# A change to a kernel

A Trainium2 kernel in Tile. Each change is traced through the code before it is run; then its result is given, and at the end why.

## The inputs

From the reference program:

~~~python
D_MODEL = 2048
BATCH = 1
SEQ = 512
DEPTH = 1
DEC_BATCH = 8
DEC_SEQ = 4
PAST_LEN = 4096
PAGE_SIZE = 128
D_MIX = D_MODEL
W_A = D_MIX // 2
W_B = D_MIX - W_A
HGRN_EXPAND = 128
H_A = W_A // HGRN_EXPAND
DK = HGRN_EXPAND
DV = W_A // H_A
CONV_W = 3
N_META = 16
CHUNK = 64
EPS = 1e-6
F_FLOOR = 1e-30
SPLITS = (W_A, W_A, W_A, W_A, W_B, W_B, W_B, W_B)
D_IN = sum(SPLITS)
kernel_name = "hymba_hgrn2_shortconv_decode_step"
_drawn_inputs = setup_inputs
def setup_inputs(seed: int = 0) -> dict:
    key = jax.random.key(seed)
    ks = jax.random.split(key, 12)
    f32 = jnp.float32
    return {
        "x_prompt": jax.random.normal(ks[0], (BATCH, SEQ, D_MODEL), f32),
        "x_sample": jax.random.normal(ks[1], (DEC_BATCH, DEC_SEQ, D_MODEL), f32),
        "state_hgrn": 0.5 * jax.random.normal(ks[2], (DEPTH, DEC_BATCH, H_A, DK, DV), f32),
        "state_conv": jax.random.normal(ks[3], (DEPTH, DEC_BATCH, CONV_W - 1, W_B), f32),
        "meta_tokens": jax.random.normal(ks[4], (N_META, D_MODEL), f32),
        "w_in": jax.random.normal(ks[5], (DEPTH, D_MODEL, D_IN), f32) * D_MODEL ** -0.5,
        "conv_w": jax.random.normal(ks[6], (DEPTH, CONV_W, W_B), f32) * CONV_W ** -0.5,
        "lb_param": 0.5 * jax.random.normal(ks[7], (DEPTH, H_A * DK), f32),
        "hgrn_norm_w": 1.0 + 0.02 * jax.random.normal(ks[8], (DEPTH, DV), f32),
        "w_out": jax.random.normal(ks[9], (DEPTH, D_MIX, D_MODEL), f32) * D_MIX ** -0.5,
        "pre_norm_w": 1.0 + 0.02 * jax.random.normal(ks[10], (DEPTH, D_MODEL), f32),
        "post_norm_w": 1.0 + 0.02 * jax.random.normal(ks[11], (DEPTH, D_MODEL), f32),
    }
def setup_inputs(seed=0):
    import zlib
    import numpy as np
    out = dict(_drawn_inputs(seed))
    spreads = {}
    factors = {}
    for name, (base, spread) in spreads.items():
        noise = np.random.default_rng([zlib.crc32(name.encode()), seed]).standard_normal(out[name].shape)
        drawn = base * np.exp(spread * noise) if base else spread * noise
        out[name] = __import__('jax').numpy.asarray(drawn.astype(out[name].dtype))
    for name, factor in factors.items():
        out[name] = (out[name] * factor).astype(out[name].dtype)
    return out
~~~

## The kernel

This version passes the check below. Parts that the changes do not touch are left out, as marked.

~~~python
from contextlib import ExitStack
import concourse.bass as bass
import concourse.tile as tile
from concourse import mybir
from concourse.masks import make_identity
from concourse._compat import with_exitstack
F32 = mybir.dt.float32
F32R = mybir.dt.float32r
F16 = mybir.dt.float16
BF16 = mybir.dt.bfloat16
I32 = mybir.dt.int32
U8 = mybir.dt.uint8
# ... lines 13 to 16 left out
P = 128
D = 2048
KT = D // P
SEQ = 512
NM = 16
NB = 8
TS = 4
NS = NB * TS
H = 8
LS = NM
L0 = NM + NS
TOK = NM + NS + SEQ
NOUT = NS + SEQ
W = SEQ // 2
MS = SEQ
EPS = 1e-6
FLOOR = 1e-30
KC = 8
TH = TOK // 2
LEVELS = (1, 2, 4, 8, 16, 32, 64)
KI = (0, 2, 1, 3)
# ... lines 38 to 43 stand in the diff
class _InOrder:
    def __init__(self, tc, eng):
        self.tc, self.eng = tc, eng
    def __getattr__(self, name):
        op = getattr(self.eng, name)
        return lambda *a, **k: self.tc.keep_in_program_order(op(*a, **k))
@with_exitstack
def hymba_kernel(
    ctx: ExitStack,
    tc: tile.TileContext,
    x_prompt, x_sample, state_hgrn, state_conv, meta_tokens, w_in, conv_w, lb_param,
    hgrn_norm_w, w_out, pre_norm_w, post_norm_w, masks, bmask,
    y_prompt, y_sample, ns_hgrn_p, ns_conv_p, ns_hgrn_s, ns_conv_s,
):
    nc = tc.nc
    V, A, G, T = (_InOrder(tc, e) for e in (nc.vector, nc.scalar, nc.gpsimd, nc.tensor))
    const = ctx.enter_context(tc.tile_pool(name="const", bufs=1))
    wpool = ctx.enter_context(tc.tile_pool(name="wpool", bufs=1))
    mixp = ctx.enter_context(tc.tile_pool(name="mixp", bufs=1))
    ps_mm = ctx.enter_context(tc.tile_pool(name="ps_mm", bufs=3, space=PSUM))
    mid = ExitStack()
    ps_lv = mid.enter_context(tc.tile_pool(name="ps_lv", bufs=2, space=PSUM))
    ps_o = mid.enter_context(tc.tile_pool(name="ps_o", bufs=1, space=PSUM))
    ps_tr = mid.enter_context(tc.tile_pool(name="ps_tr", bufs=2, space=PSUM))
    xin = ExitStack()
    xpool = xin.enter_context(tc.tile_pool(name="xpool", bufs=1, side="right"))
    XN = ("b11", "b21", "b22", "t1", "t2", "t3", "t4")
    xo = {n: xpool.tile([P, 2, KC, TH], F16, name=f"x_{n}") for n in XN}
    big = mixp.tile([P, KT * TOK], F32, name="big")
    bf = big.rearrange("p (h k t) -> p h k t", h=2, k=KT)
    flat = big[:, 0:KT * NOUT]
    spare = big[:, KT * NOUT:KT * TOK]
    mixf = flat.rearrange("p (e t) -> p e t", e=KT)
    att = ExitStack()
    awide = att.enter_context(tc.tile_pool(name="awide", bufs=1))
    b12 = [awide.tile([P, KC, TH], F16, name=f"b12_{i}", tag=t) for i, t in enumerate(("s0", "vbd"))]
    def xop(n):
        if n == "b12":
            return b12
        return [xo[n][:, i] for i in range(2)]
    pre = ExitStack()
    xr = pre.enter_context(tc.tile_pool(name="xr", bufs=1))
    xs = xr.tile([48, D], F32, name="xs")
    xp = [xr.tile([P, D], F32, name=f"xp{i}") for i in range(4)]
    ident = const.tile([P, P], F32, name="ident")
    make_identity(nc, ident)
    turned = xr.tile([L0, 72], F32, name="turned")
    for a, hf in enumerate((1, 0, 1)):
# ... lines 92 to 94 left out
    epst = const.tile([P, 1], F32, name="epst")
    V.memset(epst, EPS)
    mask = const.tile([P, 8, W], U8, name="mask")
    bm = const.tile([3 * NS, NB], F32, name="bm")
    cst = const.tile([P, 8, 18], F32, name="cst")
# ... lines 100 to 104 left out
    units = [(g * 1024 + i * P) for i in range(H) for pr in PAIRS for g in pr[0:2]]
    NP = len(units) // 2
    raws = {}
    ws = {}
    sws = {}
    wts = {}
    def wide(t):
# ... lines 112 to 119 stand in the diff
        raws[p, key] = raw
    def load_pair(p):
        if p < NP:
            for key in ("11", "21", "22", "12"):
                load_w(p, key)
        elif p < NP + 4:
            load_to(2 * (p - NP) + 2)
    nld = npr = 0
    def load_to(n):
# ... lines 129 to 135 stand in the diff
                raws.setdefault(nld, []).append(raw)
            nld += 1
    def prep_to(n):
        nonlocal npr
        load_to(n)
# ... lines 141 to 148 stand in the diff
            raws.pop(npr)
            npr += 1
    nc.scalar.dma_start(xs[0:NM], meta_tokens)
    nc.scalar.dma_start(xs[NM:L0], x_sample.rearrange("b t d -> (b t) d"))
    nc.sync.dma_start(wpr, pre_norm_w[0].rearrange("(r c) -> r c", c=P))
    nc.sync.dma_start(xp[0], x_prompt[0, 0:P])
# ... lines 155 to 165 left out
    par = const.tile([P, P], F32, name="par")
    wpre = par[:, 0:16]
    lb = par[:, 32:40]
    oml = par[:, 40:48]
# ... lines 170 to 172 left out
    A.activation(par[:, 127:128], epst, AF.Sqrt)
    warm = ps_mm.tile([P, SEQ], F32, name="warm", tag="mm")
    def keep_busy(n, at=ident):
        for _ in range(n):
            T.matmul(warm[:, 0:P], at, ident, start=True, stop=True)
    pt = ps_o.tile([P, SEQ], F32, name="pt_pre", tag="o")
    def cw(j, c):
        return par[:, 64 + j * 8 + c:64 + j * 8 + c + 1]
    ssp = xr.tile([P, 5, 2], F32, name="ssp")
    rst = xr.tile([P, 3, 5], F32, name="rst")
    onesb = const.tile([P, P], BF16, name="onesb")
    ones = xr.tile([P, P], F32, name="ones")
    ones_r = const.tile([P, P], F32R, name="ones_r")
    V.memset(ones, 1.0)
    V.tensor_copy(ones_r, ones)
    V.tensor_copy(onesb, ones)
    V.memset(ssp, 1.0)
    junk = wpool.tile([P, KC * P], BF16, name="junk")
    junk1 = xo["t3"].rearrange("p h k t -> p (h k t)")[:, 0:KC * P].bitcast(BF16)
    junk2 = xo["t4"].rearrange("p h k t -> p (h k t)")[:, 0:KC * P].bitcast(BF16)
    def power(dst, src, magic):
        V.tensor_scalar(dst.bitcast(I32), src.bitcast(I32), 1, None, op0=ALU.logical_shift_right)
        V.tensor_scalar(dst.bitcast(I32), dst.bitcast(I32), -1.0, magic, op0=ALU.mult, op1=ALU.add)
        V.tensor_scalar(dst.bitcast(I32), dst.bitcast(I32), EXP, None, op0=ALU.bitwise_and)
    def scale_of_tokens():
        t = par[:, 116:117]
        T.transpose(pt[:, 0:16], wpr, ident[0:16, 0:16])
        V.tensor_copy(wpre, pt[:, 0:16])
        V.tensor_reduce(t, wpre, axis=AX.X, op=ALU.max, apply_absolute_value=True)
        V.tensor_tensor(t, t, t, op=ALU.mult)
        T.transpose(pt[0:1, 128:256], t, ident)
        m = par[0:1, 117:118]
        V.tensor_reduce(m, pt[0:1, 128:256], axis=AX.X, op=ALU.max)
        T.matmul(pt[:, 256:257], ones[0:1, :], m, start=True, stop=True)
        power(sxk[:, 0:1], pt[:, 256:257], float(0x5F3759DF + (8 << 23)))
# ... lines 208 to 214 stand in the diff
    def scale_of_weights(p, cols=(0, 4), tag="tr"):
        t = sws[p]
        sb = wpool.tile([P, 1], BF16, name=f"sb_{p}_{cols[0]}", tag="sb", bufs=3)
        sc = wpool.tile([P, 3], F32, name=f"sc_{p}_{cols[0]}", tag="sc", bufs=4)
        V.tensor_reduce(sc[:, 0:1], t[:, cols[0]:cols[1]], axis=AX.X, op=ALU.add)
        V.tensor_copy(sb, sc[:, 0:1])
        pool = {"tr": ps_tr, "lv": ps_lv}[tag]
        ps = pool.tile([P, SEQ], F32, name=f"pss_{p}_{cols[0]}", tag=tag)
        T.matmul(ps[:, 0:1], onesb, sb, start=True, stop=True)
        power(sc[:, 0:1], ps[:, 0:1], MAGIC)
        V.tensor_scalar(sc[:, 1:2].bitcast(I32), sc[:, 0:1].bitcast(I32), -1.0, sxk[:, 1:2], op0=ALU.mult, op1=ALU.add)
# ... lines 226 to 274 stand in the diff
    def finish_side():
        while side["gen"] is not None:
            if next(side["gen"], 0) == 0:
                side["gen"] = None
    def tick():
        side["n"] += 1
        if side["gen"] is not None and side["n"] % side["every"] == 0:
            if next(side["gen"], 0) == 0:
                side["gen"] = None
    def mmk(o, w, x, k, off, first, last, onto=False):
        xh, xl = (t[:, k, off:TH] for t in x)
        T.matmul(o, w[:, 0, k, :], xh, start=first, stop=False, skip_group_check=onto)
        T.matmul(o, w[:, 0, k, :], xl, start=False, stop=False, skip_group_check=onto)
        T.matmul(o, w[:, 1, k, :], xh, start=False, stop=last, skip_group_check=onto)
    def mmtile(name, off):
        return ps_mm.tile([P, SEQ], F32, name=name, tag="mm")[:, 0:TH - off]
# ... lines 291 to 302 stand in the diff
            V.scalar_tensor_tensor(dst, o, c[:, 2:3], add, op0=ALU.mult, op1=ALU.subtract)
# ... lines 304 to 320 stand in the diff
                    sink(i, hf, o, None)
            for key in ("11", "12", "21", "22"):
                ws.pop((p, key))
            return
        aa = mmtile(f"ma{p}", off)
        cc = mmtile(f"mc{p}", off)
        dd = mmtile(f"md{p}", off)
        m1, q, t = (ev.tile([P, TH], F32, name=f"{t}_{p}", tag=t)[:, 0:n] for t in ("e1", "e2", "e3"))
        plan = (
            ("11", "b11", aa, True, lambda: put(p, 0, m1, aa)),
            ("s1", "t1", cc, True, lambda: put(p, 0, t, cc)),
            ("s2", "t2", aa, False, lambda: put(p, 0, q, aa)),
            ("12", "b21", dd, True, lambda: sink(0, 0, dd, m1)),
            ("s3", "t3", aa, False, lambda: sink(1, 1, aa, t)),
            ("s4", "b22", cc, False, lambda: sink(0, 1, cc, q)),
# ... lines 336 to 342 stand in the diff
    def norm_x(x, n, i):
        s0, z, r = rst[:n, 0, i:i + 1], rst[:n, 1, i:i + 1], rst[:n, 2, i:i + 1]
        A.activation(junk1[:n], x[:, 0:D // 2], AF.Square, accum_out=ssp[:n, i, 0:1])
        V.scalar_tensor_tensor(junk2[:n], x[:, D // 2:D], 1.0, x[:, D // 2:D], op0=ALU.mult,
                               op1=ALU.mult, accum_out=ssp[:n, i, 1:2])
        V.tensor_tensor(s0, ssp[:n, i, 0:1], ssp[:n, i, 1:2], op=ALU.add)
        A.activation(r, s0, AF.Sqrt, bias=epst[0:n], scale=1.0 / D)
        V.tensor_scalar(z, s0, -0.5 / D, -0.5 * EPS, op0=ALU.mult, op1=ALU.add)
        V.reciprocal(r, r)
        V.scalar_tensor_tensor(z, r, z, r, op0=ALU.mult, op1=ALU.mult)
        V.scalar_tensor_tensor(r, z, 1.5, r, op0=ALU.add, op1=ALU.mult)
        for c in range(2):
            c = slice(c * D // 2, (c + 1) * D // 2)
            (G if i > 2 else V).tensor_scalar(x[:, c], x[:, c], r, None, op0=ALU.mult)
    def turn_x(hf, k):
        pool, tag = ((ps_tr, "tr"), (ps_lv, "lv"))[k % 2]
        ps = pool.tile([P, SEQ], F32, name=f"xt{hf}_{k}", tag=tag)
        ks = slice(k * P, (k + 1) * P)
        T.transpose(ps[:, 0:48], xs[:, ks], turned[:, 24 * hf:24 * hf + 48])
        for b in range(2):
            T.transpose(ps[:, 48 + b * P:48 + (b + 1) * P], xp[2 * hf + b][:, ks], ident)
        A.activation(bf[:, hf, k, :], ps[:, 24:24 + TH], AF.Copy, scale=wsc[:, k:k + 1])
        if k % 2:
            n = f"b{1 + k // KC}{1 + hf}"
            kk = slice((k - 1) % KC, (k - 1) % KC + 2)
            h, l = xop(n)
            G.tensor_copy(h[:, kk], bf[:, hf, k - 1:k + 1])
            V.tensor_tensor(l[:, kk], bf[:, hf, k - 1:k + 1], h[:, kk], op=ALU.subtract)
    def t_steps():
        b11, b21, b12_, b22 = (bf[:, hf, KC * j:KC * j + KC] for hf in range(2) for j in range(2))
        def do(n, dst, a, b, op, eng, sign, c):
            c = slice(4 * c, 4 * c + 4)
            d = dst[:, c].rearrange("p k t -> p (k t)")
            h, l = (t[:, c].rearrange("p k t -> p (k t)") for t in xop(n))
            eng.tensor_tensor(d, a[:, c].rearrange("p k t -> p (k t)"), b[:, c].rearrange("p k t -> p (k t)"), op=op)
            A.activation(h, d, AF.Copy, scale=sign)
            V.scalar_tensor_tensor(l, d, sign, h, op0=ALU.mult, op1=ALU.subtract)
        for args in (("t1", b11, b11, b12_, ALU.subtract, G, 1.0), ("t3", b12_, b22, b12_, ALU.subtract, G, 1.0),
                     ("t2", b22, b22, b11, ALU.add, V, -1.0), ("t4", b21, b22, b21, ALU.subtract, V, 1.0)):
            for c in range(2):
                yield lambda args=args, c=c: do(*args, c)
    scale_of_tokens()
    norm_x(xs, 48, 0)
    norm_x(xp[0], P, 1)
    squares(0, ("11",))
    norm_x(xp[1], P, 2)
    squares(0, ("12",))
    keep_busy(4, raws[0, "12"][:, 0, :])
# ... lines 391 to 397 stand in the diff
        xn = f"b{1 + k // KC}{1 + hf}"
        mmk(o, ws[0, f"{a}{1 + k // KC}"], xop(xn), k % KC, 0, k == 0, k == KT - 1)
    LAG = 4
    def second(j):
        if j < 2:
            squares(0, (("21",), ("22",))[j])
        elif j == 2:
# ... lines 405 to 414 stand in the diff
        11: lambda: second(3),
        14: lambda: second(4),
    }
    for k in range(KT + LAG):
        if k < KT:
# ... lines 420 to 429 left out
    maskf = wpool.tile([P, 8, P], F32, name="maskf", tag="raw", bufs=6)
    scr = wpool.tile([NB * 2, 1024], F32, name="scr", tag="raw", bufs=6)
    nc.sync.dma_start(maskf, masks)
    nc.sync.dma_start(scr, state_conv[0].rearrange("b j c -> (b j) c"))
    load_pair(2)
    steps1 = prep_steps(1)
# ... lines 436 to 442 stand in the diff
    V, A, G, T = nc.vector, nc.scalar, nc.gpsimd, nc.tensor
    lbm = const.tile([P, 8], F32, name="lbm")
    lbe = const.tile([P, 8], F32, name="lbe")
    V.tensor_tensor(lbm, lb, lb, op=ALU.max)
    V.tensor_tensor(lbm, lb, lbm, op=ALU.subtract)
    A.activation(lbe, lbm, AF.Sigmoid)
    A.activation(lbm, lbm, AF.Sigmoid, scale=-1.0)
    V.reciprocal(lbm, lbm)
    V.tensor_tensor(lbe, lbe, lbm, op=ALU.mult)
    V.reciprocal(lbm, lbe)
    V.tensor_tensor(lbe, lbe, lbm, op=ALU.mult)
    V.tensor_tensor(lb, lbe, lbe, op=ALU.subtract)
    V.tensor_scalar(oml, lb, -1.0, 1.0, op0=ALU.mult, op1=ALU.add)
    V.tensor_copy(mask[:, :, 0:P], maskf)
    V.tensor_copy(mask[:, :, P:W], maskf)
    cbuf = const.tile([P, 8, 16], F32, name="cbuf")
# ... lines 459 to 465 left out
    ev = xin.enter_context(tc.tile_pool(name="ev", bufs=1, side="right"))
    work = att.enter_context(tc.tile_pool(name="work", bufs=1))
# ... lines 468 to 475 left out
    A.activation(q_m, ident[:, 0:1].to_broadcast([P, 320]), AF.Copy, scale=0.0)
# ... lines 477 to 480 left out
    def tl(name, n, bufs=1, p=P, dt=F32, pool=None):
        return (pool or work).tile([p, n], dt, name=name, tag=name, bufs=bufs)
# ... lines 483 to 487 left out
    def spread(t, n, m):
        return t.rearrange("p two (n o) -> p n two o", o=1).to_broadcast([P, n, 2, m])
    def sequence(t, hf, off, ms, q_order=False):
        e, od = (W, 0) if q_order else (0, W)
        n = 3 if off == 0 else 2
        m = t[:, ms:ms + 16 * n].rearrange("p (g h r) -> p g h r", h=2, r=8)[:, :, hf, :]
        r = t[:, od + P * hf:od + P * hf + P]
        yield m, slice(0, 8 * n), 8
        yield t[:, e + P * hf:e + P * hf + P], slice(8 * n, 8 * n + P), None
        yield r[:, ::-1], slice(8 * n + P, 8 * n + 2 * P), None
    def put_sequence(p, i, t, hf, off, ms, o, add, q_order=False):
        for d, c, r in sequence(t, hf, off, ms, q_order):
# ... lines 500 to 502 left out
            put(p, i, d, cut(o), cut(add) if add is not None else None)
    def two(t):
        return t.rearrange("p (h t) -> p h t", h=2)
    def head(h, p0, first=None):
        f = tl("f", 640)
        vt = tl("vt", 624)
        def fi(i, hf, o, add):
            put_sequence(p0, i, (f, vt)[i], hf, 0, MS, o, add)
        if first:
            fi(0, 0, first[0], None)
            fi(1, 0, first[1], None)
            o = mmtile("mm0_3", 0)
            for k in range(KT):
                if k % 4 == 0:
                    next(steps1)()
                plain(o, "2", 1, k)
                if k == 2:
                    fi(0, 1, first[2], None)
            for key in ("11", "12", "21", "22"):
                ws.pop((0, key))
# ... lines 523 to 525 left out
        A.copy(
            vt[:, MS + L0:624].rearrange("p (r t) -> p r t", r=2),
            vt[:, MS + NM:MS + L0].rearrange("p (o t) -> p o t", o=1).to_broadcast([P, 2, NS]),
# ... lines 529 to 531 left out
        def qz(i, hf, o, add):
            nonlocal q
            if i == 0:
                if q is None:
# ... lines 536 to 538 left out
            else:
                put(p0 + 1, i, two(g)[:, hf], o, add)
                zs = ev.tile([P, TH - 8], F32, name="zs", tag="xt")
                A.activation(zs, two(g)[:, hf], AF.Sigmoid)
                V.tensor_tensor(two(g)[:, hf], two(g)[:, hf], zs, op=ALU.mult)
        pair(p0 + 1, 8, qz, t_steps() if first else ())
        kb = tl("kb", 640)
        fu, ku = f[:, 0:MS + L0], kb[:, 0:MS + L0]
        A.activation(ku, fu, AF.Sigmoid, scale=-1.0)
# ... lines 548 to 558 stand in the diff
        v = tl("v", SEQ)
        A.copy(v, vps)
        yield
        vps2 = ps_tr.tile([P, SEQ], F32, name="vps2", tag="tr")
        T.transpose(vps2[0:NM, 0:P], vt[:, MS:MS + NM], ident)
        T.transpose(vps2[0:3 * NS, P:2 * P], vt[:, MS + NM:624], ident)
        vm, vs = spare[0:NM, 0:P], spare[0:NS, P:2 * P]
        vh = tl("vh", P, p=3 * NS, dt=F32R)
        A.copy(vm, vps2[0:NM, 0:P])
        A.copy(vs, vps2[0:NS, P:2 * P])
        A.copy(vh, vps2[0:3 * NS, P:2 * P])
        V.tensor_tensor(vh[NS:2 * NS], vps2[NS:2 * NS, P:2 * P], vh[NS:2 * NS].bitcast(F32),
                        op=ALU.subtract)
        def sums(a, b, n, shaped, tag):
            pd = work.tile([P, n], F32, name="pd", tag=tag, bufs=2 if tag == "kc" else 1)
            hl = awide.tile([P, NB * P], F32R, name="vbd", tag="vbd")
            hi, lo = hl[:, 0:n], hl[:, n:2 * n]
            V.tensor_tensor(shaped(pd), a, b, op=ALU.mult)
            A.copy(hi, pd)
            V.tensor_tensor(lo, pd, hi.bitcast(F32), op=ALU.subtract)
            yield
            ps = ps_lv.tile([P, SEQ], F32, name="lv0", tag="lv")
            T.matmul(ps[:, 0:n], ones_r, hi, start=True, stop=False)
            T.matmul(ps[:, 0:n], ones_r, lo, start=False, stop=True)
            return ps
        def level_s(li, m):
            pss = ps_tr.tile([P, SEQ], F32, name="lvs", tag="tr")[0:NS, 0:NS]
            T.matmul(pss, kb[:, MS + NM:MS + L0], q[:, MS:MS + NS], start=True, stop=True)
# ... lines 587 to 594 left out
        ps = yield from sums(swap(kb)[:, ::-1, :], swap(q), SEQ, swap, "kt")
        V.copy_predicated(
            a_t[:, 0:SEQ].rearrange("p (r c) -> p r c", c=P),
            mask[:, 0, 0:P].rearrange("p (o c) -> p o c", o=1).to_broadcast([P, 4, P]),
            ps.rearrange("p (r c) -> p r c", c=P),
# ... lines 600 to 609 left out
        def split_states(r):
            hl = awide.tile([P, NB * P], F32R, name="vbd", tag="vbd")
            src = s0[:, 4 * r:4 * r + 4, :].rearrange("p b v -> p (b v)")
            A.copy(hl[:, 0:SEQ], src)
            V.tensor_tensor(hl[:, SEQ:2 * SEQ], src, hl[:, 0:SEQ].bitcast(F32), op=ALU.subtract)
            s0r.append(hl)
        def old_states(r):
            hl = s0r[r]
            ps = ps_tr.tile([P, SEQ], F32, name="pss", tag="tr")
            for i in range(2):
                c = (2 * r + i) * 2 * NS
                hi, lo = (hl[:, a + i * W:a + (i + 1) * W] for a in (0, SEQ))
                if i:
                    T.matmul(ps[0:NS, 0:W], q_m[:, c:c + NS], lo, start=False, stop=False)
                T.matmul(ps[0:2 * NS, 0:W], q_m[:, c:c + 2 * NS], hi, start=(i == 0), stop=(i == 1))
                if i == 0:
                    T.matmul(ps[0:NS, 0:W], q_m[:, c:c + NS], lo, start=False, stop=False)
            for i in range(2):
                o = ps[0:2 * NS, i * P:(i + 1) * P]
# ... lines 629 to 634 left out
        for li, m in enumerate(LEVELS):
            n = W // (2 * m)
            if m == 1:
                ps = yield from sums(pairs(kb, 1)[:, :, ::-1, :], pairs(q, 1), W, lambda t: halves(t, 1), "kc")
            else:
                kc = tl("kc", W, bufs=2)
                A.copy(halves(kc, m), pairs(kb, m))
                yield
                ps = ps_lv.tile([P, SEQ], F32, name="lv", tag="lv")
                for j in range(2):
                    T.matmul(ps[:, j * P:(j + 1) * P], kc[:, j * P:(j + 1) * P],
# ... lines 646 to 648 left out
            V.copy_predicated(pairs(a_t, m), halves(mask[:, li + 1, :], m), halves(ps[:, 0:W], m))
# ... lines 650 to 656 left out
            V.tensor_tensor(pairs(kb, m), pairs(kb, m), spread(pk, n, m), op=ALU.mult)
            V.tensor_tensor(pairs(q, m), pairs(q, m), spread(pq, n, m), op=ALU.mult)
            if m <= 8:
                e = MS + (L0 if m <= 2 else NM)
                kv = halves(kb[:, MS:e], m)[:, :, 0, :]
                pv = pm[:, MS // m:e // m].rearrange("p (n two) -> p n two", two=2)
                V.tensor_tensor(kv, kv, pv[:, :, 1:2].to_broadcast([P, (e - MS) // (2 * m), m]), op=ALU.mult)
            if m <= 2:
                qv = halves(q[:, MS:MS + NS], m)[:, :, 1, :]
                pv = pm[:, (MS + NM) // m:(MS + L0) // m].rearrange("p (n two) -> p n two", two=2)
                V.tensor_tensor(qv, qv, pv[:, :, 0:1].to_broadcast([P, NS // (2 * m), m]), op=ALU.mult)
# ... lines 668 to 670 left out
            if 2 * m == TS:
                V.tensor_copy(
                    kbs.rearrange("p (r t) -> p r t", r=3),
                    kb[:, MS + NM:MS + L0].rearrange("p (o t) -> p o t", o=1).to_broadcast([P, 3, NS]),
# ... lines 675 to 678 left out
                V.tensor_tensor(ql, qs, qh.bitcast(F32), op=ALU.subtract)
# ... lines 680 to 682 left out
        yield
        kps = ps_tr.tile([P, SEQ], F32, name="kps", tag="tr")
        for j in range(4):
            T.transpose(kps[:, j * P:(j + 1) * P], kb[:, j * P:(j + 1) * P], ident)
        kt = tl("kt", SEQ)
        A.copy(kt, kps)
        kps2 = ps_tr.tile([P, SEQ], F32, name="kps2", tag="tr")
        T.transpose(kps2[0:NM, 0:P], kb[:, MS:MS + NM], ident)
# ... lines 691 to 693 left out
        A.copy(ktm, kps2[0:NM, 0:P])
        A.copy(kh, kps2[0:3 * NS, P:2 * P])
        V.tensor_tensor(kh[2 * NS:3 * NS], kps2[2 * NS:3 * NS, P:2 * P],
                        kh[2 * NS:3 * NS].bitcast(F32), op=ALU.subtract)
        st = work.tile([P, 5, P], F32, name="st", tag="st", bufs=1)
        yield
        dm = ps_tr.tile([P, SEQ], F32, name="dm", tag="tr")
        T.matmul(dm[:, 0:P], ktm, vm, start=True, stop=True)
        V.tensor_copy(st[:, 0, :], dm[:, 0:P])
        ds = ps_tr.tile([P, SEQ], F32, name="ds", tag="tr")
        for j in range(4):
            c = slice(j * P, (j + 1) * P)
            T.matmul(ds[:, c], kt[:, c], v[:, c], start=True, stop=True)
        for j in range(4):
# ... lines 708 to 714 stand in the diff
            c = slice(j * P, (j + 1) * P)
            cq = slice(QI[j] * P, (QI[j] + 1) * P)
            T.matmul(po[:, c], a_t[:, cq], v[:, KI[j] * P:(KI[j] + 1) * P], start=True, stop=False)
            T.matmul(po[:, c], q[:, cq], st[:, j, :], start=False, stop=True)
        sq = work.tile([P, 640], F32, name="sq", tag="kt")
        A.activation(sq[:, 0:SEQ], po, AF.Square)
        yield
        pso = ps_tr.tile([P, SEQ], F32, name="pso", tag="tr")
        po_s = pso[0:NS, 0:P]
        T.matmul(po_s, as_t, vs, start=True, stop=False)
        T.matmul(po_s, fold, sel, start=False, stop=True)
        A.activation(sq[0:NS, SEQ:640], po_s, AF.Square)
        V.tensor_reduce(ssq[:, 0:4], sq[:, 0:SEQ].rearrange("p (j v) -> p j v", v=P),
                        axis=mybir.AxisListType.X, op=ALU.add)
        V.tensor_reduce(ssq[0:NS, 4:5], sq[0:NS, SEQ:640], axis=mybir.AxisListType.X, op=ALU.add)
# ... lines 730 to 732 left out
        V.tensor_scalar(u.bitcast(I32), z.bitcast(I32), 1, None, op0=ALU.logical_shift_right)
        V.tensor_scalar(r.bitcast(I32), u.bitcast(I32), -1.0, float(0x5F3759DF), op0=ALU.mult, op1=ALU.add)
        for _ in range(3):
# ... lines 736 to 738 left out
        V.tensor_tensor(
            sq[:, 0:SEQ].rearrange("p (j v) -> p j v", v=P), po.rearrange("p (j v) -> p j v", v=P),
            r[:, 0:4].rearrange("p (j o) -> p j o", o=1).to_broadcast([P, 4, P]), op=ALU.mult,
        )
        V.tensor_scalar(sq[0:NS, SEQ:640], po_s, r[0:NS, 4:5], None, op0=ALU.mult)
        V.tensor_tensor(s0, s0, p4.rearrange("p (b o) -> p b o", o=1).to_broadcast([P, NB, P]),
                        op=ALU.mult)
        vbd = awide.tile([P, NB * P], F32R, name="vbd", tag="vbd")[0:3 * NS]
        V.tensor_tensor(
            vbd.rearrange("p (b v) -> p b v", b=NB),
            vh.bitcast(F32).rearrange("p (o v) -> p o v", o=1).to_broadcast([3 * NS, NB, P]),
            bm.rearrange("p (b o) -> p b o", o=1).to_broadcast([3 * NS, NB, P]), op=ALU.mult,
        )
        for i in range(2):
            yield
            dss = ps_tr.tile([P, SEQ], F32, name="dss", tag="tr")
# ... lines 755 to 761 stand in the diff
        for j in range(4):
            T.transpose(mps[:, j * P:(j + 1) * P], sq[:, j * P:(j + 1) * P], ident)
        def quad(t):
            return t.rearrange("p (j two c) -> p j two c", two=2, c=P)
        for tw in range(2):
            src = quad(mps)[:, :, tw, ::-1] if tw else quad(mps)[:, :, tw, :]
            V.scalar_tensor_tensor(quad(mixf[:, h, NS:NOUT])[:, :, tw, :], src, hnw,
                                   two(g)[:, :, 16 + tw * P:16 + (tw + 1) * P], op0=ALU.mult, op1=ALU.mult)
        yield
        mps2 = ps_tr.tile([P, SEQ], F32, name="mps2", tag="tr")
        T.transpose(mps2[:, 0:NS], sq[0:NS, SEQ:640], ident[0:NS, 0:NS])
        def groups(t):
            return t.rearrange("p (g h r) -> p g h r", h=2, r=8)
        for hf in range(2):
            V.scalar_tensor_tensor(groups(mixf[:, h, 0:NS])[:, :, hf], groups(mps2[:, 0:NS])[:, :, hf], hnw,
                                   g[:, hf * (TH - 8):hf * (TH - 8) + 16].rearrange("p (g r) -> p g r", r=8),
                                   op0=ALU.mult, op1=ALU.mult)
    def conv(c, p0):
        cs = tl("cs", 2 * (TH - 6), pool=ev)
        xt = tl("xt", 2 * (TH - 6), pool=ev)
        u = tl("u", SEQ + 2, pool=ev)
        us = ev.tile([P, NB, 6], F32, name="us", tag="us", bufs=1)
# ... lines 784 to 799 left out
        y = tl("y", NOUT, pool=ev)
        ym = tl("ym", NS, pool=ev)
        yp = two(y)[:, :, 16:]
        ysm = ym.rearrange("p (b t) -> p b t", t=TS)
        for j in range(3):
# ... lines 805 to 811 stand in the diff
                V.scalar_tensor_tensor(ysm, ssrc, cw(j, c), ysm, op0=ALU.mult, op1=ALU.add)
        for hf in range(2):
            V.tensor_copy(two(y)[:, hf, 0:16].rearrange("p (g r) -> p g r", r=8),
                          ym.rearrange("p (g h r) -> p g h r", h=2, r=8)[:, :, hf, :])
        V.tensor_copy(cst[:, c, 0:2], u[:, SEQ:SEQ + 2])
        V.tensor_copy(cst[:, c, 2:18].rearrange("p (b j) -> p b j", j=2), us[:, :, 4:6])
        gz = ev.tile([P, NOUT], F32, name="gz", tag="cs")
        def bz(i, hf, o, add):
            yh, gh = two(y)[:, hf], two(gz)[:, hf]
            if i == 0 and add is None:
                V.scalar_tensor_tensor(yh, o, scs[p0 + 1][0][:, 1:2], yh, op0=ALU.mult, op1=ALU.mult)
            elif i == 0:
                t = ev.tile([P, TH - 8], F32, name="bg", tag="xt")
                put(p0 + 1, i, t, o, add)
                V.tensor_tensor(yh, yh, t, op=ALU.mult)
            else:
                put(p0 + 1, i, gh, o, add)
                zs = ev.tile([P, TH - 8], F32, name="zs", tag="xt")
                A.activation(zs, gh, AF.Sigmoid)
# ... lines 831 to 837 left out
    for i in range(H):
# ... lines 839 to 843 left out
    ps_x = ctx.enter_context(tc.tile_pool(name="ps_x", bufs=4, space=PSUM))
    ps_y = ctx.enter_context(tc.tile_pool(name="ps_y", bufs=1, space=PSUM))
    opa = ctx.enter_context(tc.tile_pool(name="opa", bufs=1))
    mh = [opa.tile([P, NOUT], F32R, name=f"mh{e}") for e in range(EARLY)]
    ml = [opa.tile([P, NOUT], F32R, name=f"ml{e}") for e in range(EARLY)]
    def split(e):
        A.copy(mh[e], mixf[:, e, :])
        V.tensor_tensor(ml[e], mixf[:, e, :], mh[e].bitcast(F32), op=ALU.subtract)
# ... lines 852 to 854 left out
    op = ctx.enter_context(tc.tile_pool(name="op", bufs=1, side="right"))
# ... lines 856 to 859 left out
    cso = op.tile([18, SEQ], F32, name="cso", tag="wpo", bufs=2)
    cso2 = op.tile([18, SEQ], F32, name="cso2", tag="wpo", bufs=2)
    def conv_state(i, t):
        pc = ps_y.tile([P, SEQ], F32, name="pc", tag="y")
        for c in range(4):
            T.transpose(pc[0:18, c * P:(c + 1) * P], cst[:, 4 * i + c, :], ident)
        A.copy(t, pc[0:18, :])
# ... lines 867 to 873 stand in the diff
        if i:
            return flat[:, (i - 1) * D + c.start:(i - 1) * D + c.stop]
        j, d = divmod(c.start, D // 2)
        return yts[j][:, d:d + c.stop - c.start]
    ROWS_A = (1, 2, 0)
    SA = NS + W
    ND = D // W
# ... lines 881 to 884 left out
    def load_res(i):
        a, b = RT[i]
        t = op.tile([P, D], F32, name="xres", tag="xres", bufs=4)
# ... lines 888 to 893 left out
    def load_wpo(g):
        wpo = op.tile([P, SEQ], F32, name="wpo", tag="wpo", bufs=2)
        nc.gpsimd.dma_start(wpo, post_norm_w[:, g * SEQ:(g + 1) * SEQ].to_broadcast([P, SEQ]))
        wpos[g] = wpo
    def steps(dp, c, late):
        for k in range(4):
            wh, wl = wts[n0 + 2 * dp + c // 2][c % 2]
            yield 4 * c + k, wide(wh)[:, k, :], wide(wl)[:, k, :]
            if late and later and (k == 3 or dp == ND - 1 and (k > 0 or c > 0)):
                fn, *args = later.pop(0)
                fn(*args)
    def feat(o, dp, c, d):
        s_ = slice(d * P, (d + 1) * P)
        for e, wh, wl in steps(dp, c, d):
            T.matmul(o, wh[:, s_], mh[e][:, 0:SA], start=(e == 0), stop=False)
            T.matmul(o, wh[:, s_], ml[e][:, 0:SA], start=False, stop=False)
            T.matmul(o, wl[:, s_], mh[e][:, 0:SA], start=False, stop=(e == KT - 1))
    def toks(o, dp, c, t):
        s_ = slice(SA + t * P, SA + (t + 1) * P)
        for e, wh, wl in steps(dp, c, True):
            T.matmul(o, mh[e][:, s_], wh, start=(e == 0), stop=False)
            T.matmul(o, mh[e][:, s_], wl, start=False, stop=False)
            T.matmul(o, ml[e][:, s_], wh, start=False, stop=(e == KT - 1))
    def take_feat(o):
        yT = op.tile([P, SA], F32, name="yT", tag="yT", bufs=4)
        A.copy(yT, o)
        yTs.append(yT)
    def take(o, dp, i):
        n = RT[i][1] - RT[i][0]
        ys = yt_of(i, slice(dp * W, (dp + 1) * W))
        jk = op.tile([P, W], F32, name="jk", tag="jk", bufs=2)
        A.activation(jk[0:n], o, AF.Square, accum_out=acc[0:n, i, dp:dp + 1])
# ... lines 926 to 928 left out
    def turn_y(i, dp, ts, where=(ps_y, "y")):
# ... lines 930 to 932 left out
        for k, yT in enumerate(ts):
# ... lines 934 to 937 left out
    def turn(dp, *where):
        ts = list(yTs)
# ... lines 940 to 945 left out
    def load_res0():
        for c in (0, D // 2):
            t = wpool.tile([P, KC, P], F32, name="xres0", tag="raw", bufs=6).rearrange("p k e -> p (k e)")[0:NS]
            nc.gpsimd.dma_start(t, x_sample.rearrange("b t d -> (b t) d")[:, c:c + D // 2])
            xs0.append(t)
    def most():
        V.tensor_reduce(fin[:, 0, :], acc[:, :, 0:ND - 1], axis=mybir.AxisListType.X, op=ALU.add)
        V.tensor_scalar(fin[:, 0, :], fin[:, 0, :], 1.0 / D, EPS, op0=ALU.mult, op1=ALU.add)
        V.tensor_scalar(fin[:, 1, :], fin[:, 0, :], -0.5, None, op0=ALU.mult)
        A.activation(fin[:, 2, 0:1], epst, AF.Sqrt)
    CUTS = {
        1: ((0, 512, False), (512, 1024, False), (1024, D, False)),
        2: ((0, 512, True), (512, 1024, True), (1024, 1536, True), (1536, D, True)),
        0: ((0, 1024, False), (1024, D, False)),
        3: ((0, 704, False), (1408, D, True), (704, 1408, False)),
        4: ((0, 384, False), (1536, D, True), (384, 896, False), (896, 1536, False)),
    }
    ORD = (0, 2, 1), (0, 2, 1, 3)
    def scale_of(i):
        n = RT[i][1] - RT[i][0]
        last = acc[0:n, i, ND - 1:ND]
        part, zp, r, z = (fin[0:n, j, i:i + 1] for j in range(4))
        A.activation(r, last, AF.Sqrt, bias=part, scale=1.0 / D)
        V.tensor_scalar(z, last, -0.5 / D, zp, op0=ALU.mult, op1=ALU.add)
        V.reciprocal(r, r)
        V.scalar_tensor_tensor(z, r, z, r, op0=ALU.mult, op1=ALU.mult)
        V.scalar_tensor_tensor(r, z, 1.5, r, op0=ALU.add, op1=ALU.mult)
    def add(i, j):
# ... lines 974 to 977 left out
        if both:
            A.activation(yt, yt, AF.Copy, scale=r)
# ... lines 980 to 992 left out
    for dp in range(ND):
# ... lines 994 to 1001 left out
        if dp < ND - 1:
            for c in range(4):
                if c % 2 == 0:
                    prep_to(n0 + 2 * dp + c // 2 + 2)
# ... lines 1006 to 1015 left out
        else:
            prep_to(n0 + KT)
# ... lines 1018 to 1039 left out
_INS = ['x_prompt', 'x_sample', 'state_hgrn', 'state_conv', 'meta_tokens', 'w_in', 'conv_w',
# ... lines 1041 to 1043 left out
def _constants():
# ... lines 1045 to 1048 left out
    for i, w in enumerate(LEVELS):
        ok = (t[:, None] // (2 * w) == t[None, :] // (2 * w)) & (t[:, None] // w != t[None, :] // w)
        m[:, i + 1] = ok
    b = (np.arange(3 * NS)[:, None] % NS // TS == np.arange(NB)[None, :]).astype(np.float32)
    return m, b
def kernel(**inputs):
    import numpy as _np
    import concourse.bacc as _bacc
# ... lines 1057 to 1063 stand in the diff
    for name, a in given:
        arrays[f"in_{name}_dram"] = a
        args.append(nc.dram_tensor(f"in_{name}_dram", a.shape, _mybir.dt.from_np(a.dtype), kind="ExternalInput").ap())
    for i, (shape, dtype) in enumerate(_OUTS):
        dt = _mybir.dt.from_np(_np.dtype(dtype))
        args.append(nc.dram_tensor(f"out_{i}_dram", shape, dt, kind="ExternalOutput").ap())
# ... lines 1070 to 1073 left out
~~~

## The check

Each version is built for the chip and then run in the instruction-level simulator with its race detector on. The run must end, and the outputs must be finite and agree with the reference within bounds. A version can fail by a data race, a semaphore race, a deadlock, NaN or inf, wrong values, a read of memory that it has not written, or a refusal by the build. The simulator fills memory that was never written with NaN and refuses most reads of bytes that still belong to an earlier tile. Tile gives a tile its slot at its first write; tiles of one tag take their slots in the order in which the code first writes them, while other ready work may be reordered; a deadlock over slots is found when the kernel is built.

## Change 1, to the kernel above

~~~diff
--- before.py
+++ after.py
@@ -38,6 +38,7 @@
 QI = (2, 0, 3, 1)
 EARLY = 7
 PAIRS = ((1, 2, 0), (0, 3, 8), (5, 6, 6), (4, 7, 8))
+SEVEN = (0, 1, 2)
 PLAIN = 2
 MAGIC = float(0x5F3759DF + (14 << 23))
 EXP = 0x7F800000
@@ -112,8 +113,7 @@
         return t.rearrange("p (k two) e -> p k (two e)", two=2)
     def load_w(p, key):
         i, j = int(key[0]) - 1, int(key[1]) - 1
-        own = key == "22"
-        raw = wpool.tile([P, KC, P], F32, name=f"raw{key}_{p}", tag="raw22" if own else "raw", bufs=3 if own else 6)
+        raw = wpool.tile([P, KC, P], F32, name=f"raw{key}_{p}", tag="raw", bufs=6)
         c0 = units[2 * p + i]
         src = w2d[j * KC * P:(j + 1) * KC * P, c0:c0 + P]
         nc.sync.dma_start(raw, src.rearrange("(k p) e -> p k e", p=P))
@@ -129,7 +129,7 @@
         nonlocal nld
         while nld < min(n, KT):
             for kc in range(KT // KC):
-                raw = wpool.tile([P, KC, P], F32, name=f"rawo_{nld}_{kc}", tag="raw22", bufs=3)
+                raw = wpool.tile([P, KC, P], F32, name=f"rawo_{nld}_{kc}", tag="raw", bufs=6)
                 dp, c = divmod(nld * 2 + kc, 4)
                 src = w_out[0][c * SEQ:(c + 1) * SEQ, dp * W:(dp + 1) * W]
                 nc.sync.dma_start(wide(raw), src.rearrange("(k p) e -> p k e", p=P))
@@ -141,8 +141,8 @@
         while npr < min(n, KT):
             for kc in range(KT // KC):
                 raw = raws[npr][kc]
-                wh = wpool.tile([P, KC, P], F32R, name=f"wh_{npr}_{kc}", tag="w", bufs=6)
-                wl = wpool.tile([P, KC, P], F32R, name=f"wl_{npr}_{kc}", tag="raw", bufs=6)
+                wh = wpool.tile([P, KC, P], F32R, name=f"wh_{npr}_{kc}", tag="w", bufs=8)
+                wl = wpool.tile([P, KC, P], F32R, name=f"wl_{npr}_{kc}", tag="w", bufs=8)
                 A.copy(wh, raw)
                 V.tensor_tensor(wl, raw, wh.bitcast(F32), op=ALU.subtract)
                 wts.setdefault(npr, []).append((wh, wl))
@@ -208,7 +208,7 @@
         V.tensor_scalar(wsc, wpre, sxk[:, 0:1], None, op0=ALU.mult)
         V.tensor_scalar(sxk[:, 1:2], sxk[:, 0:1].bitcast(I32), -1.0, float(381 << 23), op0=ALU.mult, op1=ALU.add)
     def squares(p, keys):
-        t = sws.setdefault(p, wpool.tile([P, 8], F32, name=f"sq_{p}", tag="sq", bufs=4))
+        t = sws[p] if p in sws else sws.setdefault(p, wpool.tile([P, 8], F32, name=f"sq_{p}", tag="sq", bufs=4))
         for key in keys:
             c = ("11", "12", "21", "22").index(key)
             A.activation(junk, raws[p, key].rearrange("p k e -> p (k e)"), AF.Square, accum_out=t[:, c:c + 1])
@@ -226,49 +226,46 @@
         V.tensor_scalar(sc[:, 2:3], sc[:, 1:2], -1.0, None, op0=ALU.mult)
         return sc
     scs = {}
-    def new_w(p, key):
-        if (p, key) not in ws:
-            own = key == "22"
-            ws[p, key] = wpool.tile([P, 2, KC, P], F16, name=f"w{key}_{p}", tag="w22" if own else "w", bufs=2 if own else 6)
-        return ws[p, key]
-    pin = tc.keep_in_program_order
-    def split_w(p, key, raw):
-        w = new_w(p, key)
+    def seven(p):
+        return p >= PLAIN and p % 4 in SEVEN
+    def split_w(p, key):
+        raw = raws[p, key]
+        w = ws[p, key] = wpool.tile([P, 2, KC, P], F16, name=f"w{key}_{p}", tag="w", bufs=8)
         s = scs[p][int(key[0] == "2")][:, 0:1]
-        keep = pin if key[0] == "s" else (lambda ins: ins)
-        keep(A.activation(w[:, 0], raw, AF.Copy, scale=s))
-        keep(V.scalar_tensor_tensor(w[:, 1].rearrange("p k e -> p (k e)"), raw.rearrange("p k e -> p (k e)"), s,
-                               w[:, 0].rearrange("p k e -> p (k e)"), op0=ALU.mult, op1=ALU.subtract))
-    def sum_w(p, key, into, add):
-        t = raws[p, into]
-        nc.gpsimd.dma_start(t, raws[p, add], accum_op=ALU.add)
-        raws[p, key] = t
+        A.activation(w[:, 0], raw, AF.Copy, scale=s)
+        V.scalar_tensor_tensor(w[:, 1].rearrange("p k e -> p (k e)"), raw.rearrange("p k e -> p (k e)"), s,
+                               w[:, 0].rearrange("p k e -> p (k e)"), op0=ALU.mult, op1=ALU.subtract)
+    def sum_w(p, key, a, b, into=None):
+        if into is None:
+            raws[p, key] = wpool.tile([P, KC, P], F32, name=f"{key}_{p}", tag="ssum", bufs=2)
+        else:
+            raws[p, key] = raws[p, into]
+        V.tensor_tensor(raws[p, key], raws[p, a], raws[p, b], op=ALU.add)
     def prep_steps(p):
-        yield lambda: squares(p, ("11", "21"))
+        if seven(p):
+            yield lambda: squares(p, ("22", "12"))
+            def first():
+                scs[p] = [scale_of_weights(p)] * 2
+                split_w(p, "11")
+            def s1():
+                sum_w(p, "s1", "21", "22")
+                split_w(p, "s1")
+            def s2():
+                sum_w(p, "s2", "s1", "11", "s1")
+                split_w(p, "s2")
+            def s3():
+                sum_w(p, "s3", "21", "11", "21")
+                split_w(p, "s3")
+            def last():
+                sum_w(p, "s4", "s2", "12", "s2")
+                split_w(p, "s4")
+                split_w(p, "22")
+            yield from (first, s1, s2, s3, lambda: split_w(p, "12"), last)
+            return
         yield lambda: squares(p, ("22", "12"))
         yield lambda: scs.__setitem__(p, [scale_of_weights(p)] * 2)
-        for key in ("11", "21", "22", "12"):
-            yield lambda key=key: split_w(p, key, raws[p, key])
-    AHEAD = (
-        (0, 0, lambda p: (split_w(p, "s2", raws[p, "s2"]), sum_w(p, "s4", "22", "12"))),
-        (0, 4, lambda p: split_w(p, "s4", raws[p, "s4"])),
-        (1, 0, lambda p: (split_w(p, "22", raws[p, "22"]), sum_w(p, "s1", "22", "21"))),
-        (1, 1, lambda p: (split_w(p, "11", raws[p, "11"]), sum_w(p, "s3", "21", "11"))),
-        (1, 3, lambda p: (split_w(p, "s1", raws[p, "s1"]), sum_w(p, "s2", "22", "11"))),
-        (1, 5, lambda p: split_w(p, "12", raws[p, "12"])),
-        (1, 6, lambda p: split_w(p, "s3", raws[p, "s3"])),
-        (2, 5, lambda p: squares(p, ("11", "21"))),
-        (2, 6, lambda p: (squares(p, ("12", "22")), scs.__setitem__(p, [scale_of_weights(p)] * 2))),
-    )
-    def step(p, j):
-        for ahead, at, fn in AHEAD:
-            q = p + ahead
-            if p + 1 == PLAIN:
-                at += 1
-            if PLAIN <= q < NP and at == j:
-                fn(q)
-        if p + 1 == NP and j in (5, 6):
-            prep_to(j - 4)
+        for key in ("11", "12", "21", "22"):
+            yield lambda key=key: split_w(p, key)
     side = {"gen": None, "every": 0, "n": 0}
     def start(gen, every):
         side.update(gen=gen, every=every, n=0)
@@ -291,12 +288,12 @@
     def product(o, p, key, xn, off, first, last):
         w, x = ws[p, key], xop(xn)
         for k in range(KC):
-            mmk(o, w, x, k, off, first and k == 0, last and k == KC - 1, p >= PLAIN and not first)
+            mmk(o, w, x, k, off, first and k == 0, last and k == KC - 1, seven(p) and not first)
             tick()
     def put(p, i, dst, o, add=None):
         c = scs[p][i]
         if add is None:
-            A.activation(dst, o, AF.Copy, scale=c[:, 2:3] if i and p >= PLAIN else c[:, 1:2])
+            A.activation(dst, o, AF.Copy, scale=c[:, 2:3] if i and seven(p) else c[:, 1:2])
         elif i == 0:
             V.scalar_tensor_tensor(dst, o, c[:, 1:2], add, op0=ALU.mult, op1=ALU.add)
         else:
@@ -304,17 +301,22 @@
     def pair(p, off, sink, extra=()):
         n = TH - off
         load_pair(p + 2)
+        nxt = list(prep_steps(p + 1)) if p + 1 < NP else [lambda: None] * 5 + [lambda: prep_to(1), lambda: prep_to(2)]
+        due = iter(nxt)
         extra = iter(extra)
-        if p < PLAIN:
+        def step(j):
+            if p == 1 and j == 0:
+                squares(2, ("11", "21"))
+            if seven(p) or j:
+                next(due, lambda: None)()
+            if j == 5 and p + 2 < NP:
+                squares(p + 2, ("11", "21"))
+        if not seven(p):
             for j in range(8):
                 hf, i, kk = j // 4, j // 2 % 2, j % 2
                 if kk == 0:
                     o = mmtile(f"mm{p}_{hf}_{i}", off)
-                if j == 0:
-                    squares(p + 1, ("11", "21"))
-                    squares(p + 1, ("12", "22"))
-                    scs[p + 1] = [scale_of_weights(p + 1)] * 2
-                step(p, j)
+                step(j)
                 next(extra, lambda: None)()
                 product(o, p, f"{i + 1}{kk + 1}", f"b{kk + 1}{hf + 1}", off, kk == 0, kk == 1)
                 if kk:
@@ -336,7 +338,7 @@
             ("22", "t4", aa, False, lambda: sink(1, 0, aa, None)),
         )
         for j, (key, xn, o, st, then) in enumerate(plan):
-            step(p, j)
+            step(j)
             product(o, p, key, xn, off, st, True)
             then()
             ws.pop((p, key))
@@ -391,7 +393,7 @@
     sc0 = scale_of_weights(0, (0, 2))
     keep_busy(6)
     scs[0] = [sc0, None]
-    split_w(0, "11", raws[0, "11"])
+    split_w(0, "11")
     load_pair(1)
     f0 = [mmtile(f"mm0_{j}", 0) for j in range(3)]
     def plain(o, a, hf, k):
@@ -405,10 +407,10 @@
             scs[0][1] = scale_of_weights(0, (2, 4))
         else:
             key = ("21", "22")[j - 3]
-            split_w(0, key, raws[0, key])
+            split_w(0, key)
     side_work = {
         1: lambda: norm_x(xp[2], P, 3),
-        3: lambda: split_w(0, "12", raws[0, "12"]),
+        3: lambda: split_w(0, "12"),
         6: lambda: second(0),
         8: lambda: second(1),
         10: lambda: second(2),
@@ -436,7 +438,9 @@
     for k in range(KT + LAG):
         if k < KT:
             turn_x(1, k)
-        if k in (8, 12, 16):
+        if k == 8:
+            squares(1, ("11", "21"))
+        if k in (12, 16):
             next(steps1)()
         if k >= LAG:
             plain(f0[2], "1", 1, k - LAG)
@@ -548,11 +552,11 @@
         A.activation(fu, fu, AF.Sigmoid)
         V.tensor_scalar(fu, fu, oml[:, h:h + 1], lb[:, h:h + 1], op0=ALU.mult, op1=ALU.add)
         V.tensor_scalar(fu, fu, FLOOR, None, op0=ALU.max)
-        V.tensor_scalar(ku, ku, oml[:, h:h + 1], None, op0=ALU.mult)
-        start(attend(h, f, kb, q, vt, g), 6 if h == H - 1 else 10)
+        A.activation(ku, ku, AF.Copy, scale=oml[:, h:h + 1])
+        start(attend(h, f, kb, q, vt, g), 6 if h == H - 1 else 11)
     def attend(h, f, kb, q, vt, g):
         s0 = awide.tile([P, NB, P], F32, name="s0", tag="s0")
-        nc.sync.dma_start(s0, state_hgrn[0, :, h].rearrange("b k v -> k b v"))
+        nc.gpsimd.dma_start(s0, state_hgrn[0, :, h].rearrange("b k v -> k b v"))
         vps = ps_tr.tile([P, SEQ], F32, name="vps", tag="tr")
         for j in range(4):
             T.transpose(vps[:, j * P:(j + 1) * P], vt[:, j * P:(j + 1) * P], ident)
@@ -708,7 +712,7 @@
             i = KI[j]
             V.scalar_tensor_tensor(st[:, j + 1, :], st[:, j, :], p128[:, i:i + 1],
                                    ds[:, i * P:(i + 1) * P], op0=ALU.mult, op1=ALU.add)
-        pin(nc.sync.dma_start(ns_hgrn_p[0, 0, h], st[:, 4, :]))
+        nc.gpsimd.dma_start(ns_hgrn_p[0, 0, h], st[:, 4, :])
         yield
         po = ps_o.tile([P, SEQ], F32, name="po", tag="o")
         for j in range(4):
@@ -755,7 +759,7 @@
             T.matmul(dss, kh, vbd[:, i * SEQ:(i + 1) * SEQ], start=True, stop=True)
             V.tensor_tensor(s0[:, 4 * i:4 * i + 4, :], s0[:, 4 * i:4 * i + 4, :],
                             dss.rearrange("p (b v) -> p b v", v=P), op=ALU.add)
-        pin(nc.sync.dma_start(ns_hgrn_s[0, :, h].rearrange("b k v -> k b v"), s0))
+        nc.gpsimd.dma_start(ns_hgrn_s[0, :, h].rearrange("b k v -> k b v"), s0)
         yield
         yield
         mps = ps_tr.tile([P, SEQ], F32, name="mps", tag="tr")
@@ -805,7 +809,7 @@
             src = two(u[:, j:j + SEQ])
             ssrc = us[:, :, j:j + TS]
             if j == 0:
-                V.tensor_scalar(yp, src, cw(j, c), None, op0=ALU.mult)
+                A.activation(yp, src, AF.Copy, scale=cw(j, c))
                 V.tensor_scalar(ysm, ssrc, cw(j, c), None, op0=ALU.mult)
             else:
                 V.scalar_tensor_tensor(yp, src, cw(j, c), yp, op0=ALU.mult, op1=ALU.add)
@@ -867,7 +871,7 @@
         cc = slice(i * SEQ, (i + 1) * SEQ)
         nc.gpsimd.dma_start(ns_conv_p[0, 0, :, cc], t[0:2])
         nc.gpsimd.dma_start(ns_conv_s[0, :, :, cc].rearrange("b j c -> (b j) c"), t[2:18])
-    yts = [wpool.tile([P, KC, P], F32, name=f"yts{i}", tag="w22", bufs=2).rearrange("p k e -> p (k e)")[0:NS]
+    yts = [wpool.tile([P, KC, P], F32, name=f"yts{i}", tag="ssum", bufs=2).rearrange("p k e -> p (k e)")[0:NS]
            for i in range(2)]
     RT = [(0, NS)] + [(NS + i * P, NS + (i + 1) * P) for i in range(4)]
     def yt_of(i, c):
@@ -1057,7 +1061,7 @@
     import concourse.tile as _tile
     from concourse import mybir as _mybir
     from concourse.bass_utils import run_bass_kernel_spmd as _run
-    nc = _bacc.Bacc("TRN2", target_bir_lowering=False, num_devices=1, dynamic_dma_scratch_size=1024)
+    nc = _bacc.Bacc("TRN2", target_bir_lowering=False, num_devices=1, dynamic_dma_scratch_size=4096)
     arrays, args = {}, []
     given = [(n, _np.ascontiguousarray(inputs[n])) for n in _INS]
     given += list(zip(("masks", "bmask"), _constants()))
~~~

### Trace

1. The diff, in order.
- `SEVEN = (0, 1, 2)` is added.
- `load_w`, `load_to`: tag "raw22" (3) goes; all use "raw" (6).
- `prep_to`: `wh` and `wl` both use "w" (8).
- `squares`: the `sq` tile is made only once.
- `new_w`, `pin`, `AHEAD` go. `split_w(p, key)` uses "w" (8). `sum_w` becomes a VectorE add, with new tag "ssum" (2). `prep_steps` gets a seven-product branch.
- `product`, `put`, `pair` follow `seven(p)`; `step` runs an iterator.
- Start-up: `squares(1, ("11","21"))` at k == 8, `next(steps1)` at 12 and 16.
- `ku` scaling and the first conv tap move to ScalarE; `start` goes from 10 to 11.
- Three DMAs move from sync to gpsimd. `yts` uses "ssum". DMA scratch goes from 1024 to 4096.

2. Space. Each raw, w and sum tile takes 8·128·4 = 4096 B per partition. Removed: raw22 3·4096 = 12288, w22 2·4096 = 8192. Added: w 2·4096 = 8192, ssum 2·4096 = 8192. The net is −4096 B. If the scratch number is bytes per partition, it adds 3072, leaving −1024 B. No growth.

3. Which pairs take which path? `units` has 8·4·2 = 64 entries, so NP = 32. Pairs 0 and 1 are plain by PLAIN; 2 is seven, 3 plain, 4, 5, 6 seven, and so on; 30 is seven and 31 plain.

4. Are all four squares present before `scale_of_weights(p)` reads columns 0:4? Pair 1: "11","21" at k == 8, "22","12" at k == 12, the scale at k == 16, and the range KT+LAG = 20 reaches 16. Pair 2: "11","21" at p == 1, j == 0, "22","12" at j == 1, the scale inside `first` at j == 2. Pair 3: "11","21" at j == 5 of pair 1, the rest at j == 0 of pair 2, the scale at j == 1. Pair 31 gets its first two at j == 5 of pair 29. No column is read unwritten.

5. Does every step run? A seven pair has j = 0..6, seven calls, against a list of 7 (seven next) or 6 (plain next). A plain pair skips j = 0 and has j = 1..7, seven calls. `steps1` has 6 entries: 2 in the start-up loop, 4 in `head` at k = 0, 4, 8, 12. All weights exist before their product.

6. Sums. The old DMAs gave s1 = 22+21, s2 = s1+11, s3 = 21+11, s4 = s2+12. The new order is `sum_w(p,"s1","21","22")`, then `s2` into s1's tile after s1 is split, `s3` into 21 after s1 has read it, `s4` into s2's tile after the split. The values agree. 21 is not itself a product key in a seven pair, while 22 now stays intact for its split. In-place adds use identical patterns, so no partial overlap arises.

7. Signs. For a plain pair `put` must use `c[:, 1:2]` for i == 1, as weights and x are unsigned there; `i and seven(p)` gives that. `product` writes start only on the first key, and the `skip_group_check` flag follows the same test. In `bz`, pair p0+1 = 4i+3 is always plain, so its `add is None` branch is taken for i == 0 with `scs[...][:, 1:2]`, a positive scale.

8. Slots of "w", seven to seven. At step j, j old tiles are used up. Live tiles after the splits of j = 1..5 are (7−j)+j = 7. At j = 6 `last` makes two: 1+5+2 = 8. Even with strict rotation, tile 12 (fifth) at j = 5 wants the old s3, fourth, whose product is plan entry 4, already issued. It fits.

9. Plain to seven. Four old tiles, "11" last read at j = 4. At j = 4: 4+3 = 7; j = 5: 3+4 = 7; j = 6: 2+5 = 7; j = 7: 1+7 = 8. Start-up holds pairs 0 and 1, 4+4 = 8. It fits.

10. Pair 31. `prep_to(1)` runs at j = 6: 2+4 = 6 live. `prep_to(2)` at j = 7 makes four more: 1+4+4 = 9, over 8. Is it a deadlock? The ninth, `wl_1_1`, wants the slot of "22", whose last reader is the product of j = 7, traced afterwards on TensorE. That product needs "22" and the `o` taken at j = 6, neither of which depends on `wl_1_1`. The engines are plain `nc.*` here, so ready work passes the blocked VectorE write. The suspicion closes on that dependence.

11. Slots of "raw". Pair p holds p+1's four, and `load_pair(p + 2)` takes "11","21" in the other two. When p+1 is a seven pair, "22","12" of p+2 wait for 11 and 21 of p+1, last read by the s3 sum and split (j = 4 or 5). They are first read in the next pair. `squares(p+2, ("11","21"))` at j == 5 needs only the two that fit. Start-up: 0's four, 1's four, maskf, scr, then 2's; 2's "11" wants a slot freed by maskf, scr or a split of pair 1, and is read at pair 1, j = 0. No cycle.

12. Slots of "ssum". One per seven pair, last read in `last`; pair 30's is done during pair 29, and `yts` comes later. In the output phase an index takes 4 "w" tiles and one is prepared ahead: 8. At dp = 7 indices 14 and 15 hold 8. The value of `n0` is in left-out lines.

13. ScalarE operands. `oml[:, h:h+1]` and `cw(j, c)` are [P,1] fp32 scales; the Trainium skill's ScalarE page gives scale as an immediate or a [128,1] pointer. `yp` and `src` are both [P,2,256].

14. The gpsimd DMAs. s0 is [128, 8, 128] with 512-byte runs, 1024 descriptors a side, no PSUM, no cast; the hangs page warns of the SWDGE ring's size, and the scratch grows fourfold with it. The s0 and st slots are tile dependencies, so completion is waited for.

15. The side generator at every 11 issues fewer steps per head (120 ticks of conv give 10, where 112 gave 11). `finish_side` call sites are left out; nothing printed makes a tile depend on the exact count.

16. Weighing. Sums, signs and squares are complete before use, and slots meet 8 and 6. The riskiest access is `wl_1_1` at pair 31, closed by the independence of the last product from it. The remaining risk sits in reordering over slots and the descriptor ring. The forecast is that the version passes.

Verdict before the run: it passes the check (chance of passing: 84 in 100).

### Result

The version deadlocked.

~~~text
DeadlockException: Deadlock detected!
Tile s0_1126 (needed by I-1127, InstDMACopy from kernel.py::559) is waiting for a slot of tag 's0' (without tag= or offset=, a tile's tag is its name) of pool 'awide' (bufs=1); all of that tag's slots are held by b12_0_90.
Tile vbd_1181 (needed by I-1183, InstTensorCopy from kernel.py::581) is waiting for a slot of tag 'vbd' (without tag= or offset=, a tile's tag is its name) of pool 'awide' (bufs=1); all of that tag's slots are held by b12_1_91.
Tile kc_1351 (needed by I-1352, InstTensorCopy from kernel.py::645) is waiting for a slot of tag 'kc' (without tag= or offset=, a tile's tag is its name) of pool 'work' (bufs=2); all of that tag's slots are held by kc_1295, pd_1237.
Tile us_3493 (needed by I-3494, InstTensorCopy from kernel.py::788) is waiting for a slot of tag 'us' (without tag= or offset=, a tile's tag is its name) of pool 'ev' (bufs=1); all of that tag's slots are held by us_2278.
Tile raw22_6_1708 (needed by I-1709, InstDMACopy from kernel.py::119) is waiting for a slot of tag 'raw' of pool 'wpool' (bufs=6); all of that tag's slots are held by raw11_5_1373, raw11_6_1704, raw12_5_1379, raw21_5_1375, raw21_6_1706, raw22_5_1377.
Tile kb_2269 (needed by I-2270, InstActivation from kernel.py::551) is waiting for a slot of tag 'kb' (without tag= or offset=, a tile's tag is its name) of pool 'work' (bufs=1); all of that tag's slots are held by kb_1054.
If the tiles on a line above must be live at the same time, raise bufs= for their tag or give some of them another tag.
  line 1074, in kernel: with _tile.TileContext(nc) as tc:
~~~

## Trying a fix

Line 1: `s0_1126` waits for the one slot of tag "s0", held by `b12_0_90`; line 2: `vbd_1181` waits on `b12_1_91`. `awide` has bufs=1, and `b12` borrows those tags. With `SEVEN = (0, 1, 2)`, pairs 3, 7 and so on to 31 are plain, and at j = 4 a plain pair multiplies by `b12`. Head 0's `attend` starts after pair 1 and writes `s0` and `vbd`, so the borrowed slots are needed while pairs up to 31 still read `b12`. Later heads need the buffers of head 0's attention, which closes the cycle; the other lines plausibly follow. A repair must end the reads of `b12` at pair 1. Separate storage costs 2·8·280·2 = 8960 B per partition, against 1024 B saved; the seven-product plan never reads `b12`.

~~~diff
--- before.py
+++ after.py
@@ -39,5 +39,5 @@
 EARLY = 7
 PAIRS = ((1, 2, 0), (0, 3, 8), (5, 6, 6), (4, 7, 8))
-SEVEN = (0, 1, 2)
+SEVEN = (0, 1, 2, 3)
 PLAIN = 2
 MAGIC = float(0x5F3759DF + (14 << 23))
~~~

Every pair from 2 on becomes seven-product, so pair 1 is the last reader of `b12`. Tag "w" peaks at 1+7 = 8; pair 31 runs `prep_to(2)` at j = 6, wanting 1+8 = 9, but the last product does not depend on the ninth tile. Each pair has seven steps for seven calls, and no space is added. The risk left is a fault hidden behind the deadlock: output-phase slots in left-out lines, the gpsimd DMAs, or side-step timing. Passing is more likely. Chance of passing: 77 in 100.

The patched version passed the check.

The run confirms that the cycle over `b12` is gone and that the gpsimd DMAs and slot counts pass; the patched version was not run on a chip. It cures the fault and gives up the plain pairs 3, 7, …, 31. Not "must": storage of its own for `b12` would end the wait too. Its "8960 B" is gross: without `b12` the two borrowed slots shrink from 4480 to 4096 B each, leaving 8192 B net.

## Why change 1 failed

The message shows tiles waiting while an earlier tile of their tag holds the slot, and a tile holds its slot until its last access. Before the change the loop over `f"b{kk + 1}{hf + 1}"` stood under `if p < PLAIN`, so the borrowed slots were free once pair 1 had read its operand, and `attend` of head 0 is started only after that pair.

On a chip. The build stops while the instructions are being ordered, so no program exists and nothing reaches a chip.

The trace in hindsight. Step 3 listed the plain pairs correctly, and step 7 checked only scales and start flags for them. No step asked which x operand a plain pair reads. The loop passes `f"b{kk + 1}{hf + 1}"`, `xop` returns `b12` for that name, and its tiles carry the tags "s0" and "vbd". These are printed lines, and following them past pair 1 meets `s0 = awide.tile(..., tag="s0")` in `attend`.

Step 14 said "The s0 and st slots are tile dependencies" and took that as closing, without asking who held the s0 slot before. Step 11 ended with "No cycle"; its count within "raw" holds, and the wait on "raw" in the message likely stood behind the s0 cycle. Steps 8 to 10 count 8, 8 and 9 against the "w" tag, and the message names no tile of that tag. In the patched version pair 31 again wants nine, now at j = 6, and passes, so a ninth request before the last product is no fault there. Step 16 named `wl_1_1` as the riskiest access; `b12` was.

To carry over. When a change makes later iterations take a branch that only the first ones took, list every tile that branch reads and find its pool tag. The last read of a tile that borrows another tile's bufs=1 slot ahead of that other tile must not wait, directly or through other slots and engine order, for that other tile's first write.
